# A change to a kernel

A Trainium2 kernel in Tile. Each change is traced through the code before it is run; then its result is given, and at the end why.

## The inputs

From the reference program:

~~~python
D_MODEL = 1024
BATCH = 1
SEQ = 512
DEPTH = 1
S5_WIDTH = D_MODEL // 2
S5_GROUP_SIZE = 16
S5_GROUPS = S5_WIDTH // S5_GROUP_SIZE
S5_STATE = 64
S5_DT_MIN = 1e-3
S5_DT_MAX = 1e-1
POOL_WIDTH = D_MODEL // 2
POOL_WINDOWS = (2, 4, 8, 16)
POOL_GROUP_SIZE = POOL_WIDTH // len(POOL_WINDOWS)
ATTN_HEADS = 16
HEAD_DIM = 64
ATTN_WIDTH = ATTN_HEADS * HEAD_DIM
ATTN_PATTERNS = ((128, 1), (512, 4), (2048, 16))
ATTN_BLOCK = 64
N_BRANCHES = 3
IN_WIDTH = S5_WIDTH + POOL_WIDTH + 3 * ATTN_WIDTH + N_BRANCHES * D_MODEL
D_FF = 4 * D_MODEL
NORM_EPS = 1e-6
NEG_INF = -1e30
kernel_name = 'hybrid_s5_pool_dilated_attn_encoder'
_drawn_inputs = setup_inputs
def setup_inputs(seed: int = 0) -> dict:
    key = jax.random.key(seed)
    ks = jax.random.split(key, 24)
    f32 = jnp.float32
    def nrm(k, shape, scale):
        return jax.random.normal(k, shape, f32) * scale
    G, N, P = S5_GROUPS, S5_STATE, S5_GROUP_SIZE
    n_idx = jnp.arange(N, dtype=f32)
    return {
        'x': nrm(ks[0], (BATCH, SEQ, D_MODEL), 1.0),
        'norm_mix': 1.0 + nrm(ks[1], (DEPTH, D_MODEL), 0.02),
        'w_in': nrm(ks[2], (DEPTH, D_MODEL, IN_WIDTH), D_MODEL ** -0.5),
        's5_lam_re': -0.5 + nrm(ks[3], (DEPTH, 2, G, N), 0.01),
        's5_lam_im': math.pi * n_idx + nrm(ks[4], (DEPTH, 2, G, N), 0.01),
        's5_log_dt': jax.random.uniform(ks[5], (DEPTH, 2, G), f32, math.log(S5_DT_MIN), math.log(S5_DT_MAX)),
        's5_b_re': nrm(ks[6], (DEPTH, 2, G, N, P), (2 * P) ** -0.5),
        's5_b_im': nrm(ks[7], (DEPTH, 2, G, N, P), (2 * P) ** -0.5),
        's5_c_re': nrm(ks[8], (DEPTH, 2, G, P, N), N ** -0.5),
        's5_c_im': nrm(ks[9], (DEPTH, 2, G, P, N), N ** -0.5),
        's5_d': nrm(ks[10], (DEPTH, S5_WIDTH), 1.0),
        's5_w_glu': nrm(ks[11], (DEPTH, S5_WIDTH, S5_WIDTH), S5_WIDTH ** -0.5),
        'pool_w': nrm(ks[12], (DEPTH, len(POOL_WINDOWS), POOL_GROUP_SIZE, POOL_GROUP_SIZE), POOL_GROUP_SIZE ** -0.5),
        'pool_scale': 1.0 + nrm(ks[13], (DEPTH, POOL_WIDTH), 0.1),
        'w_branch_s5': nrm(ks[14], (DEPTH, S5_WIDTH, D_MODEL), S5_WIDTH ** -0.5),
        'w_branch_pool': nrm(ks[15], (DEPTH, POOL_WIDTH, D_MODEL), POOL_WIDTH ** -0.5),
        'w_branch_attn': nrm(ks[16], (DEPTH, ATTN_WIDTH, D_MODEL), ATTN_WIDTH ** -0.5),
        'w_out': nrm(ks[17], (DEPTH, D_MODEL, D_MODEL), D_MODEL ** -0.5),
        'norm_mlp': 1.0 + nrm(ks[18], (DEPTH, D_MODEL), 0.02),
        'w_up': nrm(ks[19], (DEPTH, D_MODEL, D_FF), D_MODEL ** -0.5),
        'w_down': nrm(ks[20], (DEPTH, D_FF, D_MODEL), D_FF ** -0.5),
        'norm_final': 1.0 + nrm(ks[21], (D_MODEL,), 0.02),
    }
def setup_inputs(seed=0):
    import zlib
    import numpy as np
    out = dict(_drawn_inputs(seed))
    spreads = {}
    factors = {'norm_mix': 4.517,
     's5_lam_re': 8.0,
     's5_b_re': 3.334,
     's5_b_im': 3.39,
     's5_c_re': 3.368,
     's5_c_im': 3.361,
     'norm_mlp': 3.419,
     'norm_final': 2.757}
    for name, (base, spread) in spreads.items():
        noise = np.random.default_rng([zlib.crc32(name.encode()), seed]).standard_normal(out[name].shape)
        drawn = base * np.exp(spread * noise) if base else spread * noise
        out[name] = jnp.asarray(drawn.astype(out[name].dtype))
    for name, factor in factors.items():
        out[name] = (out[name] * factor).astype(out[name].dtype)
    return out
~~~

## The kernel

This version passes the check below. Parts that the changes do not touch are left out, as marked.

~~~python
from contextlib import ExitStack
import numpy as np
import concourse.bass as bass
import concourse.tile as tile
from concourse import mybir
from concourse._compat import with_exitstack
F32 = mybir.dt.float32
F32R = mybir.dt.float32r
I32 = mybir.dt.int32
BF16 = mybir.dt.bfloat16
AF = mybir.ActivationFunctionType
ALU = mybir.AluOpType
PSUM = bass.MemoryType.PSUM
MUL, ADD, SUB = ALU.mult, ALU.add, ALU.subtract
L = 512
D = 1024
H = 16
EPS = 1e-6
MAGIC = 12582912.0
LOG2E = 1.4426950408889634
LN2_HI = 0.693359375
LN2_LO = -2.12194440054690583e-4
TWO_PI_A = 6.28125
TWO_PI_B = 0.0019350051879882812
TWO_PI_C = 3.0199157e-07
INV_2PI = 0.15915494309189535
PI = 3.1415925
GELU_C = 0.7978845608028654
NZ = 42
NRAW = 3
NWARM = 8
PACE = 0.35
PREP_WAIT = 16
SPLIT_AT = 2
W_DELAY = 2
V_STEP, M_STEP = 3, 2
V_UNIT = 6
GLU_WAIT, Y_WAIT = 14, 16
H_FROM, H_STEP = 12, 4
def ap(t, off, dims):
    return bass.AP(t.tensor, t.offset + off, dims)
def part(t):
    return list(t.ap[0])
@with_exitstack
def trunk(ctx: ExitStack, tc: tile.TileContext, a: dict, out):
    nc = tc.nc
    VE, SE, GE, TE, SP = nc.vector, nc.scalar, nc.gpsimd, nc.tensor, nc.sync
    ctx.enter_context(tc.manual_schedule())
    def pool(name, bufs=1, **kw):
        return ctx.enter_context(tc.tile_pool(name=name, bufs=bufs, reuse_waits="tile", **kw))
    def fr(t):
        return t.bitcast(F32)
    const = pool("const")
    gv_p = pool("gv")
    small = pool("small", 24)
    xT_p = pool("xT")
    raw_p = pool("raw", NRAW)
    w_p = pool("w", 2)
    z_p = pool("z", NZ)
    ps_p = pool("ps", 8, space=PSUM)
    def z(dt=F32, n=512):
        t = z_p.tile([128, 512], dt, tag="z", name="z")
        return t if n == 512 else t[:, 0:n]
    def zr():
        return z(F32R)
    def ps():
        return ps_p.tile([128, 512], F32, tag="ps", name="ps")
    def sm(n=1):
        t = small.tile([128, 4], F32, tag="sm", name="sm")
        return t[:, 0:n]
    def raw():
        return raw_p.tile([128, 1024], F32, tag="raw", name="raw")
    def copy(eng, o, i, scale=1.0):
        if eng is SE:
            SE.activation(out=o, in_=i, func=AF.Copy, scale=scale)
        elif scale != 1.0:
            eng.tensor_scalar(out=o, in0=i, scalar1=scale, scalar2=1.0, op0=MUL, op1=MUL)
        else:
            eng.tensor_copy(out=o, in_=i)
    def tt(o, i, j, op, eng=None):
        (eng or VE).tensor_tensor(out=o, in0=i, in1=j, op=op)
    def stt(o, i, s, j, op0, op1):
        VE.scalar_tensor_tensor(out=o, in0=i, scalar=s, in1=j, op0=op0, op1=op1)
    def ts(o, i, s1, s2, op0, op1, eng=None):
        (eng or VE).tensor_scalar(out=o, in0=i, scalar1=s1, scalar2=s2, op0=op0, op1=op1)
    def split(h, l, src, scale=1.0, he=None, le=None):
        copy(he or SE, h, src, scale)
        if scale != 1.0:
            stt(l, src, scale, fr(h), MUL, SUB)
        else:
            tt(l, src, fr(h), SUB, le)
    def mm3(o, wh, wl, xh, xl, first, last):
        TE.matmul(o, wh, xh, start=first, stop=False)
        TE.matmul(o, wh, xl, start=False, stop=False)
        TE.matmul(o, wl, xh, start=False, stop=last)
    clock = [0, 0]
    put_off = []
    background = []
    def later(n, f):
        clock[1] += 1
        put_off.append((clock[0] + n, clock[1], f))
    def tick():
        clock[0] += 1
        due = sorted(x for x in put_off if x[0] <= clock[0])
        if due:
            put_off[:] = [x for x in put_off if x[0] > clock[0]]
            for _, _, f in due:
                f()
        for b in background:
            if b[0] <= clock[0]:
                try:
                    b[0] = clock[0] + (next(b[1]) or 1)
                except StopIteration:
                    b[0] = None
        background[:] = [b for b in background if b[0] is not None]
    def start(gen):
        background.append([clock[0] + 1, gen])
    def finish():
        while background:
            tick()
    def run(qs):
        for q in qs:
            q()
            tick()
# ... lines 125 to 127 left out
    def add_piece(src, kind="w"):
        pieces.append((src, kind))
        return len(pieces) - 1
    def raw_to(i):
        while state["raw"] <= min(i, len(pieces) - 1):
            k = state["raw"]
            src = pieces[k][0]
            A, B = src.shape[1], src.shape[2]
            r = raw()[:, 0:A * B].rearrange("p (a b) -> p a b", a=A)
            SP.dma_start(out=r, in_=src)
            raws[k] = r
            state["raw"] += 1
    def split_ops():
# ... lines 141 to 143 left out
        A, B = src.shape[1], src.shape[2]
        box = {}
        he = VE if i == 0 else SE
        def high():
            r = box["r"] = raws.pop(i)
            if kind == "z":
                box["h"] = [zr() for _ in range(A)]
                box["l"] = [zr() for _ in range(A)]
                for k in range(A):
                    copy(SE, box["h"][k], r[:, k])
            else:
                h = w_p.tile([128, 1024], F32R, tag="wh", name="wh")[:, 0:A * B].rearrange("p (a b) -> p a b", a=A)
                copy(he, h, r)
                box["h3"] = h
                box["h"] = [h[:, k] for k in range(A)]
        def low():
            r = box["r"]
            if kind == "z":
                for k in range(A):
                    tt(box["l"][k], r[:, k], fr(box["h"][k]), SUB)
            else:
                l = w_p.tile([128, 1024], F32R, tag="wl", name="wl")[:, 0:A * B].rearrange("p (a b) -> p a b", a=A)
                tt(l, r, fr(box["h3"]), SUB)
                box["l"] = [l[:, k] for k in range(A)]
            splits[i] = (box["h"], box["l"])
            raw_to(i + NRAW)
        return high, low
    def split_now(n=1):
        for _ in range(n):
            for f in split_ops():
                f()
    def use(i):
        j = i + 1
        while j < len(pieces) - 1 and pieces[j][1] == "z":
            j += 1
        d = SPLIT_AT
        while state["split"] <= min(j, len(pieces) - 1):
            hi, lo = split_ops()
            later(d, hi)
            later(d + 1, lo)
            d += 3
        return splits[i]
    def cols(w, c0, n=128):
        return w[:, c0:c0 + n].rearrange("(k p) f -> p k f", p=128)
    def rows(w, k0, nk, c0, n=512):
        return w[k0 * 128:(k0 + nk) * 128, c0:c0 + n].rearrange("(k p) f -> p k f", p=128)
    w_in, w_out, w_up, w_down = a["w_in"], a["w_out"], a["w_up"], a["w_down"]
    C_POOL, C_Q, C_K, C_V, C_G = 512, 1024, 2048, 3072, 4096
    P_v = [[add_piece(rows(w_in, k, n, C_V + 512 * hf)) for k, n in (((0, 1), (1, 1)) if hf == 0 else ((0, 2),)) + ((2, 2), (4, 2), (6, 2))]
           for hf in range(2)]
    P_s5 = [add_piece(cols(w_in, 128 * j)) for j in range(3)]
    P_qk = []
    for i in range(8):
        if i == 1:
            P_s5.append(add_piece(cols(w_in, 384)))
        P_qk.append((add_piece(cols(w_in, C_K + 128 * i)), add_piece(cols(w_in, C_Q + 128 * i))))
    P_pool = [add_piece(cols(w_in, C_POOL + 128 * j)) for j in range(4)]
    P_c1 = [(add_piece(cols(w_in, C_G + 2048 + 128 * m)), add_piece(cols(a["w_branch_attn"], 128 * m))) for m in range(8)]
    P_c2, P_c3 = [], []
    for lst, off, w in ((P_c2, 1024, a["w_branch_pool"]), (P_c3, 0, a["w_branch_s5"])):
        for m in range(0, 8, 2):
            g = [add_piece(cols(w_in, C_G + off + 128 * (m + i))) for i in range(2)]
            lst.append((g, add_piece(cols(w, 128 * m, 256))))
    P_wo = [[], []]
    for i in range(4):
        for hf in range(2):
            P_wo[hf].append(add_piece(rows(w_out, 2 * i, 2, 512 * hf), "wz"[hf]))
    P_up, P_dn = [], []
    for g in range(4):
        P_up.append([add_piece(cols(w_up, 1024 * g + 128 * m)) for m in range(8)])
        P_dn.append([[], []])
        for x in range(8):
            i, hf = (x // 2, x % 2) if g == 3 else (x % 4, x // 4)
            P_dn[g][hf].append(add_piece(rows(w_down, 8 * g + 2 * i, 2, 512 * hf), "wz"[hf] if g == 3 else "w"))
    ident = const.tile([128, 128], F32, name="ident")
    mhalf = const.tile([128, 1], F32, name="mhalf")
    GE.memset(mhalf, -0.5)
    def gvec(name):
        g = gv_p.tile([128, D], F32, tag="g", name="g")
        SP.dma_start(out=g, in_=ap(a[name], 0, [[0, 128], [1, D]]))
        return g
    def to_feature(src, hT, lT, t):
        for q in range(2):
            p = ps()
            p3 = p.rearrange("p (k t) -> p k t", k=4)
            for k in range(4):
                TE.transpose(p3[:, k], src[:, (4 * q + k) * 128:(4 * q + k + 1) * 128], ident)
            o = (slice(None), slice(4 * q, 4 * q + 4), slice(t * 128, t * 128 + 128))
            split(hT[o], lT[o], p3)
    right1 = tc.alloc_tile_pool(name="s5", bufs=1, side="right", reuse_waits="tile")
    prep_p = tc.alloc_tile_pool(name="prep", bufs=1, side="right", reuse_waits="tile")
    XS = right1.tile([128, 64, 2, 2, 16], F32, name="XS")
    Ud = tc.dram_tile([512, 512], F32, name="Ud")
    Fd = tc.dram_tile([2, 8, 4, 2, 512], F32, name="Fd")
    Kd = tc.dram_tile([512, 240], F32, name="Kd")
    gT = const.tile([128, 8], F32, name="gT")
    xT, xg_h, xg_l = {}, {}, {}
    def load_xT(k):
        xT[k] = z()
        SP.dma_start(out=xT[k], in_=a["xT"][128 * k:128 * k + 128, :])
    def split_xT(k):
        h, l = xg_h[k], xg_l[k] = zr(), zr()
        g = gT[:, k:k + 1]
        SE.activation(out=h, in_=xT[k], func=AF.Copy, scale=g)
        stt(l, xT[k], g, fr(h), MUL, SUB)
    tl0 = const.tile([128, 1], F32, name="tl0")
    SE.activation(out=tl0, in_=mhalf, func=AF.Sin)
    warm = const.tile([128, 512], BF16, name="warm")
    VE.memset(warm, 0.0)
    wp = ps()
    for _ in range(NWARM):
        TE.matmul(wp, warm[:, 0:128], warm, start=True, stop=True)
    load_xT(0)
    raw_to(0)
    SP.dma_start(out=gT, in_=a["norm_mix"])
    raw_to(1)
    load_xT(1)
    raw_to(2)
    for k in range(2, 8):
        load_xT(k)
    SP.dma_start(out=ident, in_=a["ident"])
    split_now()
    split_xT(0)
    split_now()
    split_xT(1)
    rows_ss = const.tile([128, 2, 4], F32, name="rows_ss")
    rows_rs = const.tile([128, 4], F32, name="rows_rs")
    R = prep_p.tile([128, 512], F32, name="R")
    ones = prep_p.tile([128, 128], F32, name="ones")
    VE.memset(ones, 1.0)
    xh_ = xT_p.tile([128, 8, L], F32R, tag="h", name="xh")
    xl_ = xT_p.tile([128, 8, L], F32R, tag="l", name="xl")
    xT_h, xT_l = [xh_[:, k] for k in range(8)], [xl_[:, k] for k in range(8)]
    def norm1():
# ... lines 278 to 288 left out
        s2 = sm(4)
        tt(s2, rows_ss[:, 0], rows_ss[:, 1], ADD, GE)
        ts(s2, s2, 1.0 / D, EPS, MUL, ADD, GE)
        mh4 = mhalf.to_broadcast([128, 4])
        tt(rows_rs, s2, mh4, ALU.pow, GE)
        yield 3
        rb = z()
        for t in range(4):
            ts(rb[:, t * 128:t * 128 + 128], ones, rows_rs[:, t:t + 1], 1.0, MUL, MUL)
        yield 2
        p = ps()
        for t in range(4):
            o = slice(t * 128, t * 128 + 128)
            TE.transpose(p[:, o], rb[:, o], ident)
        yield 1
        copy(SE, R, p)
        yield 1
        for k in range(8):
            tt(xT[k], xT[k], R, MUL, GE)
            yield 2
            g = gT[:, k:k + 1]
            SE.activation(out=xT_h[k], in_=xT[k], func=AF.Copy, scale=g)
            stt(xT_l[k], xT[k], g, fr(xT_h[k]), MUL, SUB)
    vt = [[None] * 2 for _ in range(4)]
    def v_evac(t, hf, p):
        vt[t][hf] = z()
        SE.activation(out=vt[t][hf], in_=p, func=AF.Copy, scale=rows_rs[:, t:t + 1])
    def tokmajor(P, lhs_h, lhs_l, ahead=None):
        acc = [ps() for _ in range(4)]
        ks = [(pi, i) for pi in P for i in range(pieces[pi][0].shape[1])]
        for k, (pi, i) in enumerate(ks):
# ... lines 320 to 323 left out
            for t in range(4):
                o = slice(t * 128, t * 128 + 128)
                mm3(acc[t], lhs_h[k][:, o], lhs_l[k][:, o], hs[i], ls[i], k == 0, k == len(ks) - 1)
                tick()
        return acc
    def v_ahead(k):
        if k < 6:
            later(1, lambda: split_xT(k + 2))
        if k == 1:
            start(norm1())
    s5c = []
    def s5_prep():
        ops = []
        def rec(cost, f):
            ops.append((cost, f))
        def pause(n):
            ops.append((None, n))
        def ts_(o, i, s1, s2, op0, op1, c=0.2):
            rec(c, lambda: ts(o, i, s1, s2, op0, op1))
        def stt_(o, i, s, j, op0, op1):
            rec(0.22, lambda: stt(o, i, s, j, op0, op1))
        def tt_(o, i, j, op, c=0.22):
            rec(c, lambda: tt(o, i, j, op))
        def cp_(o, i, c=0.2):
            rec(c, lambda: VE.tensor_copy(out=o, in_=i))
        def dma_(o, i):
            rec(0.0, lambda: SP.dma_start(out=o, in_=i))
        def set_(o, v):
            rec(0.1, lambda: VE.memset(o, v))
        lre = prep_p.tile([64, 64], F32, name="lre")
        lim = prep_p.tile([64, 64], F32, name="lim")
        ldt = prep_p.tile([64, 1], F32, name="ldt")
# ... lines 356 to 360 left out
        def tl(n=64):
            cnt[0] += 1
            return prep_p.tile([64, n], F32, name=f"sp{cnt[0]}")
        def neg(o, i, c=0.2):
            ts_(o, i, -1.0, 1.0, MUL, MUL, c)
        def rnd(o, i, mul, add=0.0):
            ts_(o, i, mul, add, MUL, ADD)
            ts_(o, o, MAGIC, -MAGIC, ADD, ADD)
        def exp_to(o, x, n):
# ... lines 370 to 379 left out
            ki = prep_p.tile([64, n], I32, name=f"ki{n}")
# ... lines 381 to 402 left out
        P = prep_p.tile([64, 9, 2, 64], F32, name="P")
# ... lines 404 to 407 left out
        m2 = prep_p.tile([64, 8, 2, 64], F32, name="m2")
        m3 = prep_p.tile([64, 8, 2, 64], F32, name="m3")
        sg = prep_p.tile([64, 2, 64], F32, name="sg")
        def cmul(dst, e0, n, br, bi, add=True):
            neg(sg[:, 0], bi)
            cp_(sg[:, 1], bi)
            sw = P[:, e0, 1]
            sw = ap(sw, 0, [part(sw), [128, n], [-64, 2], [1, 64]])
            c = 0.1 + 0.14 * n
            tt_(m2[:, :n], sw, ap(sg, 0, [part(sg), [0, n], [64, 2], [1, 64]]), MUL, c)
            tt_(dst, P[:, e0:e0 + n], ap(br, 0, [part(br), [0, n], [0, 2], [1, 64]]), MUL, c)
            if add:
                tt_(dst, dst, m2[:, :n], ADD, c)
# ... lines 421 to 435 left out
        tt_(t4, am, lim, MUL)
        tt_(t3, t3, t4, SUB)
        tt_(fim, t3, den, MUL)
        Fw = prep_p.tile([64, 8, 2, 64], F32, name="Fw")
        cmul(m3, 1, 8, fre, fim, False)
        tt_(Fw[32:64], m3[32:64], m2[32:64], ADD, 1.1)
        rv = Fw[0:32, 7]
# ... lines 443 to 447 left out
        PT = []
# ... lines 449 to 453 left out
        ff = prep_p.tile([64, 2, 2, 64], F32, name="ff")
# ... lines 455 to 459 left out
        for dd in range(2):
            for i, (x1, x2) in enumerate((("s5_bn_re", "s5_bn_im"), ("s5_bn_im", "s5_bn_re"))):
                o = slice(i * 64, i * 64 + 64)
                dma_(bs[dd][0][o], a[x1][dd])
                dma_(bs[dd][1][o], a[x2][dd])
        fs = prep_p.tile([128, 2, 64], F32, name="fs")
        A8 = right1.tile([128, 2, 2, 2, 16], F32, name="A8")
        Bb = right1.tile([128, 65, 16], F32, name="Bb")
        box = {}
        def tr(i):
            tp = box[i] = ps().rearrange("p (e g) -> p e g", e=8)
            for e in range(8):
                TE.transpose(tp[:, e], pv[i][:, e].rearrange("p r n -> p (r n)"), ident[0:64, 0:64])
        def tr2():
            tp = box[2] = ps().rearrange("p (e g) -> p e g", e=8)
            for i in range(2):
                TE.transpose(tp[:, i], ff[:, i].rearrange("p r n -> p (r n)"), ident[0:64, 0:64])
            TE.transpose(tp[:, 2], P[:, 8].rearrange("p r n -> p (r n)"), ident[0:64, 0:64])
        def ev(i):
            o, tp = PT[i], box[i]
            VE.tensor_copy(out=o[:, :, 0], in_=tp[:, :, 0:32])
            src = tp[:, 7, 32:64]
            VE.tensor_copy(out=o[:, :, 1], in_=ap(src, 0, [part(src), [-64, 8], [1, 32]]))
        def ev2():
            tp = box[2]
            VE.tensor_copy(out=fs, in_=tp[:, 0:2])
            for gp in range(2):
                o = slice(gp * 64, gp * 64 + 64)
                for ri in range(2):
                    src = tp[ri * 64:ri * 64 + 64, 2]
# ... lines 490 to 498 left out
        for i in range(2):
            PT.append(right1.tile([128, 8, 2, 32], F32, name=f"PT{i}"))
# ... lines 501 to 509 left out
            def bq(i):
                t = fs[:, i, 32 * dd:32 * dd + 32]
                return ap(t, 0, [part(t), [1, 32], [0, 16]])
# ... lines 513 to 526 left out
                spent = 0.0
                yield
    def unit_quanta(pi, hT, lT, done, ks=range(8), sub=None):
        box = {}
        q = []
        n = len(ks)
        def quantum(i):
            if i == 0:
                box["w"] = use(pi)
                box["p"] = ps()
            hs, ls = box["w"]
            wh, wl = hs[i], ls[i]
            if sub is not None:
                wh, wl = wh[:, sub], wl[:, sub]
            mm3(box["p"], wh, wl, hT[ks[i]], lT[ks[i]], i == 0, i == n - 1)
            if i == n - 1:
                done(box["p"])
        return [lambda i=i: quantum(i) for i in range(n)]
    acc0 = tokmajor(P_v[0], xg_h, xg_l, v_ahead)
    for t in range(4):
        later(1 + t, lambda t=t: v_evac(t, 0, acc0[t]))
    start(s5_prep())
    acc = tokmajor(P_v[1], xg_h, xg_l)
    for t in range(4):
        later(1 + t, lambda t=t: v_evac(t, 1, acc[t]))
    def s5_u_done(j):
        def f(up):
            us = z().rearrange("p (s c) -> p s c", s=8)
            copy(SE, us.rearrange("p s c -> p c s"), up.rearrange("p (c s) -> p c s", s=8))
            SP.dma_start(out=Ud[128 * j:128 * j + 128, :], in_=us.rearrange("p s c -> p (s c)"))
        return f
    def load_U(j):
        U = z().rearrange("p (g c) -> p g c", g=8)
        for s in range(8):
            SP.dma_start(
                out=U[16 * s:16 * s + 16],
                in_=ap(Ud, 128 * j * 512 + s * 64, [[512, 16], [16 * 512, 8], [1, 64]]),
            )
        return U
    for j in range(3):
        run(unit_quanta(P_s5[j], xT_h, xT_l, s5_u_done(j)))
    qst, khh, kll, T_t = {}, {}, {}, {}
    def k_done(i):
        def f(p):
            def part_(b):
                h = 2 * i + b
                u, o = slice(64 * b, 64 * b + 64), slice(64 - 64 * b, 128 - 64 * b)
                kh = khh[h] = zr()
                kll[h] = kl[u]
                copy(SE, kh[u], p[u])
                copy(SE, kh[o], p[u])
                later(1, lambda: tt(kl[u], p[u], fr(kh[u]), SUB))
            kl = zr()
            part_(0)
            later(2, lambda: part_(1))
        return f
    def q_done(i):
        def f(p):
            def part_(b):
                h = 2 * i + b
                u, o = slice(64 * b, 64 * b + 64), slice(64 - 64 * b, 128 - 64 * b)
                qs = qst[h] = zr()
                copy(SE, qs[u], p[u], 0.125)
                stt(qs[o], p[u], 0.125, fr(qs[u]), MUL, SUB)
            part_(0)
            later(2, lambda: part_(1))
        return f
    def load_T(h):
        t = att_p.tile([128, 896], F32, tag="T", name="T", bufs=2)
        SP.dma_start(out=t, in_=a["ttab"][h])
        T_t[h] = t
    probs = {}
    mx, den = {}, {}
    def s_quantum(h, t):
        def f():
            if t == 0:
                mx[h], den[h] = sm(4), sm(4)
                probs[h] = []
            p = ps()
            lh = qst[h][:, t * 128:t * 128 + 128]
            u = slice(64 * (h % 2), 64 * (h % 2) + 64)
            TE.matmul(p, lh, khh[h], start=True, stop=False)
            TE.matmul(p, lh[u], kll[h], start=False, stop=True)
            s = att_p.tile([128, 512], F32, tag="S", name="S", bufs=12)
            o = 384 - 128 * t
            VE.tensor_tensor_reduce(out=s, in0=p, in1=T_t[h][:, o:o + 512], scale=1.0, scalar=-3e38,
                                    op0=ADD, op1=ALU.max, accum_out=mx[h][:, t:t + 1])
            probs[h].append(s)
            nm = sm()
            ts(nm, mx[h][:, t:t + 1], -1.0, 1.0, MUL, MUL)
            def ex():
                SE.activation(out=s, in_=s, func=AF.Exp, bias=nm, accum_out=den[h][:, t:t + 1])
            def norm():
                rd = sm(4)
                VE.reciprocal(out=rd, in_=den[h])
                for i in range(4):
                    ts(probs[h][i], probs[h][i], rd[:, i:i + 1], 1.0, MUL, MUL, GE)
            later(1, ex)
            if t == 3:
                later(4, norm)
        return f
    pts = {}
    evac_i = [0]
    def t_quantum(h, kt):
        def f():
            p = ps()
            for t in range(4):
                TE.transpose(p[:, t * 128:t * 128 + 128], probs[h][t][:, kt * 128:kt * 128 + 128], ident)
            o = z()
            copy(VE if evac_i[0] % 4 == 3 else SE, o, p)
            evac_i[0] += 1
            pts[h, kt] = o
        return f
    yT_h, yT_l = {}, {}
    avp = {}
    def av_quantum(i, kt):
        def f():
            if kt == 0:
                avp[i] = ps()
            for b in range(2):
                h = 2 * i + b
                c = h % 8 * 64
                TE.matmul(avp[i][64 * b:64 * b + 64], vt[kt][h // 8][:, c:c + 64], pts[h, kt],
                          start=kt == 0, stop=kt == 3)
            if kt == 3:
                h, l = yT_h[i], yT_l[i] = zr(), zr()
                copy(SE, h, avp[i])
                later(1, lambda: tt(l, avp[i], fr(h), SUB))
        return f
    def s5_W_load(j, d):
        F, B = [z(), z()], [z(), z()]
        for ri in range(2):
            SP.dma_start(out=F[ri], in_=ap(Fd, ri * 32768 + d * 2048 + j * 512, [[4096, 8], [0, 16], [1, 512]]))
            SP.dma_start(out=B[ri], in_=ap(a[("s5_bq_re", "s5_bq_im")[ri]], (j * 2 + d) * 8192, [[0, 8], [512, 16], [1, 512]]))
        return F, B
    def s5_S(j, d, W, U):
        def f():
            p = ps()
            sp = p.rearrange("p (r g c) -> p r g c", r=2, g=4)
            for ri in range(2):
                for gp in range(4):
                    for gpar in range(2):
                        g = 2 * gp + gpar
                        TE.matmul(sp[64 * gpar:64 * gpar + 64, ri, gp], W[ri][:, 64 * g:64 * g + 64], U[:, g],
                                  start=True, stop=True)
            copy(VE, XS[:, :, :, d, 4 * j:4 * j + 4].rearrange("p c r g -> p r g c"), sp)
        return f
    def s5_scan():
        X = XS[:, 0]
        p0 = part(X)
        st = right1.tile([128, 2, 2, 2, 2, 16], F32, name="st")
        def at(c, rev=False):
            dstep = 16 + 64 * (63 - 2 * c)
            if rev:
                return ap(X, c * 64 + 32, [p0, [-32, 2], [dstep, 2], [1, 16]])
            return ap(X, c * 64, [p0, [32, 2], [dstep, 2], [1, 16]])
        def step(i):
            b = i % 2
            tt(st[:, b, 0], at(i - 1), A8[:, 0], MUL, GE)
            tt(st[:, b, 1], at(i - 1, True), A8[:, 1], MUL, GE)
            tt(st[:, b, 0], st[:, b, 0], st[:, b, 1], ADD, GE)
            tt(at(i), at(i), st[:, b, 0], ADD, GE)
        for i in range(1, 64):
            step(i)
            yield 2 if i <= 40 else 3
    upool = []
    def pool_u_done(g):
        def f(p):
            upool.append(z())
            copy(SE, upool[g], p)
        return f
    ypool_h, ypool_l = {}, {}
    def pool_gen():
        for g in range(4):
            yield from pool_mix(g)
    def pool_mix(g):
        u = pl_p.tile([128, 528], F32, tag="u", name="u", bufs=1)
        VE.memset(u[:, 0:8], 0.0)
        VE.memset(u[:, 520:528], 0.0)
        copy(SE, u[:, 8:520], upool[g])
        yield 2
        cur, n = u, 528
        sh = 1
        for lev in range(g + 1):
            nn = n - sh
            nx = pl_p.tile([128, 528], F32, tag="ua", name="ua", bufs=2)
# ... lines 713 to 719 left out
        o = pl_p.tile([128, 512], F32, tag="po", name="po", bufs=1)
        stt(o, cur[:, s0:s0 + 512], 1.0 / win, u[:, 8:520], MUL, SUB)
        yield 2
        for x0, n in ((0, left), (512 - right, right)):
            if n:
                e = pl_p.tile([128, 8], F32, tag="e", name="e", bufs=2)
                e = e[:, 0:n]
                c = 0 if x0 == 0 else 8
                tt(e, cur[:, s0 + x0:s0 + x0 + n], icnt[:, g, c:c + n], MUL)
                tt(o[:, x0:x0 + n], e, u[:, 8 + x0:8 + x0 + n], SUB)
        yield 2
        h, l = zr(), zr()
        split(h, l, o)
        yield 3
        p = ps()
        mm3(p, pw_h[:, g], pw_l[:, g], h, l, True, True)
        yield 1
        y = z()
        ts(y, p, psc[:, g:g + 1], 1.0, MUL, MUL)
        ypool_h[g] = pl_p.tile([128, 512], F32R, name=f"yph{g}")
        ypool_l[g] = pl_p.tile([128, 512], F32R, name=f"ypl{g}")
# ... lines 741 to 743 left out
    def W_load(b):
        if 0 <= b < 8:
            if b % 2 == 0:
                Ut[b // 2] = load_U(b // 2)
            FB[b] = s5_W_load(b // 2, b % 2)
    def W_mm(b):
        if 0 <= b < 8:
            s5_S(b // 2, b % 2, Wt.pop(b), Ut[b // 2])()
    def W_gen(b):
        F, B = FB.pop(b)
        W = Wt[b] = [z(), z()]
        t = [z(), z()]
        tt(t[0], F[1], B[1], MUL, GE)
        tt(t[1], F[1], B[0], MUL, GE)
        yield 2
        tt(W[0], F[0], B[0], MUL)
        yield 2
        tt(W[0], W[0], t[0], SUB)
        yield 2
        tt(W[1], F[0], B[1], MUL)
        yield 2
        tt(W[1], W[1], t[1], ADD)
    def W_ops(b):
        if 0 <= b < 8:
            start(W_gen(b))
    run(unit_quanta(P_qk[0][0], xT_h, xT_l, k_done(0)))
    run(unit_quanta(P_qk[0][1], xT_h, xT_l, q_done(0)))
    qs = unit_quanta(P_s5[3], xT_h, xT_l, s5_u_done(3))
    run(qs[:4])
    finish()
    PT, Bb, A8 = s5c
    prep_p.release()
    att_p = tc.alloc_tile_pool(name="att", bufs=1, side="right", reuse_waits="tile")
    load_T(0)
    load_T(1)
    run(qs[4:])
    for i in range(9):
        main = []
        if i < 7:
            main += unit_quanta(P_qk[i + 1][0], xT_h, xT_l, k_done(i + 1))
            main += unit_quanta(P_qk[i + 1][1], xT_h, xT_l, q_done(i + 1))
        else:
            for g in (0, 1) if i == 7 else (2, 3):
                main += unit_quanta(P_pool[g], xT_h, xT_l, pool_u_done(g))
        for s in range(8):
            if s % 4 == 0:
                W_load(2 * i + s // 4 + 1 - W_DELAY)
                W_ops(2 * i + s // 4 - W_DELAY)
            if 2 * i + s // 4 == 8 + W_DELAY and s % 4 == 3:
                start(s5_scan())
            if i >= 1:
                if s in (6, 7):
                    av_quantum(i - 1, s - 6)()
                t_quantum(2 * (i - 1) + s // 4, s % 4)()
            if i >= 2 and s < 2:
                av_quantum(i - 2, s + 2)()
            main[2 * s]()
            tick()
            main[2 * s + 1]()
            if i < 8:
                s_quantum(2 * i + s // 4, s % 4)()
                if s in (3, 7) and 2 * i + 2 + s // 4 < H:
                    load_T(2 * i + 2 + s // 4)
            if s in (2, 6):
                W_mm(2 * i + s // 4 - 1 - W_DELAY)
            tick()
    av_quantum(7, 2)()
    av_quantum(7, 3)()
    att_p.release()
    pl_p = tc.alloc_tile_pool(name="pl", bufs=1, side="right", reuse_waits="tile")
    icnt = pl_p.tile([128, 4, 16], F32, name="icnt")
    SP.dma_start(out=icnt, in_=ap(a["icnt"], 0, [[0, 128], [16, 4], [1, 16]]))
    psc = pl_p.tile([128, 4], F32, name="psc")
    SP.dma_start(out=psc, in_=a["pool_scale"])
    pwr = pl_p.tile([128, 4, 128], F32, name="pwr")
    SP.dma_start(out=pwr, in_=a["pool_w"].rearrange("g c d -> c g d"))
    pw_h = pl_p.tile([128, 4, 128], F32R, name="pw_h")
    pw_l = pl_p.tile([128, 4, 128], F32R, name="pw_l")
    split(pw_h, pw_l, pwr)
    start(pool_gen())
    acc = {}
    def gate(pi):
        box = {}
        def done(p):
            box["th"] = z()
            SE.activation(out=box["th"], in_=p, func=AF.Tanh, scale=0.5)
        return box, unit_quanta(pi, xT_h, xT_l, done)
    def branch_done(box, m, stage):
        def f(p):
            if stage == 0:
                acc[m] = z()
                stt(acc[m], box["th"], 1.0, p, ADD, MUL)
                return
            t = box["th"]
            stt(t, t, 1.0, p, ADD, MUL)
            if stage == 1:
                tt(acc[m], acc[m], t, ADD, GE)
            else:
                tt(acc[m], acc[m], t, ADD)
                h, l = mT_h[m], mT_l[m] = zr(), zr()
                def fin():
                    copy(SE, h, acc[m], 0.5)
                    later(1, lambda: stt(l, acc[m], 0.5, fr(h), MUL, SUB))
                later(1, fin)
        return f
    mT_h, mT_l = {}, {}
    Yv, YT = {}, {}
    Vld = {}
    def V_load(j):
        C = []
        for nm in ("s5_cn_re", "s5_cn_im"):
            c = z(n=256)
            for half in range(2):
                SP.dma_start(out=c[half * 64:half * 64 + 64], in_=a[nm][j])
            C.append(c)
        Vld[j] = (C, load_U(j))
    def s5_V(j):
        VT, M, X2 = {}, {}, {}
        C, U = Vld.pop(j)
        if j < 3:
            V_load(j + 1)
        for d in range(2):
            X2[d] = z().rearrange("p (g c) -> p g c", g=8)
            VE.memset(X2[d][:, :, 0 if d == 0 else 63:1 if d == 0 else 64], 0.0)
            for gq in range(2):
                def pb(i):
                    x = PT[i][:, 0, d, 8 * j + 4 * gq:8 * j + 4 * gq + 1]
                    return ap(x, 0, [part(x), [1, 4], [64, 8], [0, 16]])
                def cb(c):
                    x = c[:, (d * 8 + 4 * gq) * 16:(d * 8 + 4 * gq) * 16 + 1]
                    return ap(x, 0, [part(x), [16, 4], [0, 8], [1, 16]])
                t, v = z(), z()
                v4 = lambda x: x.rearrange("p (g t q) -> p g t q", g=4, t=8)
                tt(v4(t), cb(C[1]), pb(1), MUL, GE)
                tt(v4(v), cb(C[0]), pb(0), MUL)
                for gpar in range(2):
                    i_ = XS[64 * gpar:64 * gpar + 64, :, gq, d, 4 * j:4 * j + 4].rearrange("p c g -> p g c")
                    o = X2[d][64 * gq:64 * gq + 64, gpar:8:2]
                    if d == 0:
                        copy(SE, o[:, :, 1:64], i_[:, :, 0:63])
                    else:
                        copy(SE, o[:, :, 0:63], i_[:, :, 1:64])
                yield V_STEP
                tt(v, v, t, ADD)
                VT[d, gq] = v.rearrange("p (g x) -> p g x", g=4)
                yield M_STEP
        def kq():
            p = ps()
            kp = p.rearrange("p (g d x) -> p g d x", g=2, d=2)
            for gq in range(2):
                for d in range(2):
                    for gi in range(4):
                        dgi = d * 32 + 8 * j + 4 * gq + gi
                        TE.matmul(kp[32 * gi:32 * gi + 32, gq, d], Bb[:, dgi:dgi + 2].rearrange("p g q -> p (g q)"),
                                  VT[d, gq][:, gi], start=True, stop=True)
            Kw = z(n=480).rearrange("p (g x) -> p g x", g=2)
            copy(SE, Kw[:, :, 0:128], kp[:, :, 1])
            copy(SE, Kw[:, :, 128:240], kp[:, :, 0, 16:128])
            tt(Kw[:, :, 112:128], kp[:, :, 0, 0:16], Kw[:, :, 112:128], ADD)
            for gq in range(2):
# ... lines 904 to 916 left out
        def yq():
            p = ps()
            yp = p.rearrange("p (g x) -> p g x", g=4)
            for gp in range(4):
                for w in range(3):
                    for gpar in range(2):
                        g = 2 * gp + gpar
                        gq, gi = g // 4, g % 4
                        if w == 0:
                            lh, rh = U[:, g], M[gq][:, gi]
                        else:
                            lh, rh = X2[w - 1][:, g], VT[w - 1, gq][:, gi]
                        TE.matmul(yp[64 * gpar:64 * gpar + 64, gp], lh, rh, start=w == 0, stop=w == 2)
            b = j // 2
            if j % 2 == 0:
                Yv[b] = [z().rearrange("p (t g q) -> p t g q", t=4, g=8) for _ in range(2)]
            for th in range(2):
                copy(SE, Yv[b][th][:, :, 4 * (j % 2):4 * (j % 2) + 4].rearrange("p t g q -> p g t q"),
                     yp.rearrange("p g (t q) -> p g t q", t=8)[:, :, 4 * th:4 * th + 4])
        vq[j] = (kq, yq)
    dgs = const.tile([128, 8], F32, name="dgs")
    i16 = const.tile([128, 16], F32, name="i16")
# ... lines 939 to 941 left out
    def s5_yT(b):
        for gpar in range(2):
            YT[2 * b + gpar] = z()
        for th in range(2):
            p = ps()
            tp = p.rearrange("p (t a c) -> p t a c", t=4, a=2)
            for t in range(4):
                TE.transpose(p[:, t * 128:t * 128 + 128], Yv[b][th][:, t].rearrange("p g q -> p (g q)"), ident)
            yield 1
            for gpar in range(2):
                o = YT[2 * b + gpar].rearrange("p (c t) -> p t c", t=8)
                copy(VE, o[:, 4 * th:4 * th + 4], tp[:, :, gpar])
        xs = (2 * b, 2 * b + 1)
        ts_ = {x: z() for x in xs}
# ... lines 956 to 971 left out
        for x in xs:
            Y_h[x], Y_l[x] = zr(), zr()
            split(Y_h[x], Y_l[x], Y2[x])
    glu_w = {}
    def load_glu():
        for kx in range(4):
            r = z()
            SP.dma_start(out=r, in_=a["w_glu"][128 * kx:128 * kx + 128, :])
            glu_w[kx] = r
        yield GLU_WAIT
        for kx in range(4):
            h, l = zr(), zr()
            split(h, l, glu_w[kx])
            glu_w[kx] = (h, l)
            yield 3
    ys_h, ys_l = {}, {}
    def glu(x):
        p = ps()
        o = slice(128 * x, 128 * x + 128)
        for kx in range(4):
            h, l = glu_w[kx]
            mm3(p, h[:, o], l[:, o], Y_h[kx], Y_l[kx], kx == 0, kx == 3)
        def fin():
            t = z()
            SE.activation(out=t, in_=p, func=AF.Tanh, scale=0.25)
            stt(t, t, 1.0, Y2[x], ADD, MUL)
            ys_h[x], ys_l[x] = zr(), zr()
            later(1, lambda: split(ys_h[x], ys_l[x], t, 0.25))
        later(1, fin)
    vq = {}
    def s5_script():
# ... lines 1003 to 1031 left out
    for m in range(8):
# ... lines 1033 to 1037 left out
        run(qs)
        run(unit_quanta(P_c1[m][1], yT_h, yT_l, branch_done(box, m, 0)))
    for stage, P, yh, yl in ((1, P_c2, ypool_h, ypool_l), (2, P_c3, ys_h, ys_l)):
        for n, (gs, b) in enumerate(P):
            boxes = []
            for pi in gs:
                box, qs = gate(pi)
                boxes.append(box)
                run(qs)
            if stage == 2 and n == 0:
                finish()
            for i, m in enumerate((2 * n, 2 * n + 1)):
                run(unit_quanta(b, yh, yl, branch_done(boxes[i], m, stage), ks=range(4), sub=slice(128 * i, 128 * i + 128)))
    pl_p.release()
    right1.release()
    h_p = tc.alloc_tile_pool(name="h", bufs=1, side="right", reuse_waits="tile")
    h_t = [h_p.tile([128, 1024], F32, name=f"h{t}") for t in range(4)]
    g_mlp = gv_p.tile([128, D], F32, tag="g", name="g")
    for t in range(4):
        later(H_FROM + H_STEP * t, lambda t=t: SP.dma_start(out=h_t[t], in_=a["x"][t * 128:t * 128 + 128, :]))
    later(H_FROM + H_STEP * 4, lambda: SP.dma_start(out=g_mlp, in_=ap(a["norm_mlp"], 0, [[0, 128], [1, D]])))
    def add_h(t, hf, p):
        o = h_t[t][:, 512 * hf:512 * hf + 512]
        tt(o, p, o, ADD)
# ... lines 1062 to 1065 left out
    def add_all(hf, acc):
        for t in range(4):
            later(1 + t, lambda t=t: add_h(t, hf, acc[t]))
    add_all(0, tokmajor(P_wo[0], mh, ml))
    hh_ = xT_p.tile([128, 8, L], F32R, tag="h", name="hh")
    hl_ = xT_p.tile([128, 8, L], F32R, tag="l", name="hl")
    hT_h, hT_l = [hh_[:, k] for k in range(8)], [hl_[:, k] for k in range(8)]
    def tok_inner(P, lh, ll, t, mid=None):
        p = ps()
        o = slice(t * 128, t * 128 + 128)
        for k in range(8):
            hs, ls = splits[P[k // 2]]
            mm3(p, lh[k][:, o], ll[k][:, o], hs[k % 2], ls[k % 2], k == 0, k == 7)
            tick()
            if k == 6 and mid:
                mid()
        return p
    hn_t = {}
    def norm_rows(t, g, o):
        s2 = sm()
        SE.activation(out=o[:, 512:1024], in_=h_t[t][:, 512:1024], func=AF.Square, accum_out=s2)
        ts(s2, s2, ss_t[t], 1.0 / D, ADD, MUL, GE)
        rs = sm()
        tt(rs, s2, mhalf, ALU.pow, GE)
        stt(o, h_t[t], rs, g, MUL, MUL)
    ss_t = {}
    def first_squares(t, o):
        ss_t[t] = sm()
        SE.activation(out=o[:, 0:512], in_=h_t[t][:, 0:512], func=AF.Square, accum_out=ss_t[t])
        ts(ss_t[t], ss_t[t], 1.0, D * EPS, MUL, ADD, GE)
    def hn_tile():
        return h_p.tile([128, 1024], F32, tag="hn", name="hn", bufs=2)
    for t in range(4):
        mid = (lambda: to_feature(hn_t[t - 1], hh_, hl_, t - 1)) if t >= 1 else None
        if t == 2:
            later(0, split_now)
        p = tok_inner(P_wo[1], mh, ml, t, mid)
        hn_t[t] = hn_tile()
# ... lines 1104 to 1107 left out
    def relu2(p, aT_h, aT_l):
        r, h, l = z(), zr(), zr()
        aT_h.append(h)
        aT_l.append(l)
        SE.activation(out=r, in_=p, func=AF.Relu)
        later(1, lambda: tt(r, r, r, MUL))
        later(2, lambda: copy(SE, h, r))
        later(3, lambda: tt(l, r, fr(h), SUB))
    for g in range(4):
        aT_h, aT_l = [], []
        m0 = 0
        if g == 0:
            us = []
            for half in range(2):
                o = slice(256 * half, 256 * half + 256)
                for m in range(2):
                    if half == 0:
                        us.append((splits[P_up[0][0]] if m == 0 else use(P_up[0][1]), ps()))
                    (hs, ls), p = us[m]
                    for k in range(8):
                        mm3(p[:, o], hs[k], ls[k], hT_h[k][:, o], hT_l[k][:, o], k == 0, k == 7)
                        if k % 2 == 1 and half == 1:
                            tick()
                if half == 0:
# ... lines 1132 to 1147 left out
    t, h, o = 3, h_t[3], hn_tile()
    tok = slice(384, 512)
    first_squares(t, o)
    hg = xT_p.tile([128, 8, L], F32, tag="h", name="hg").rearrange("p a b -> p (a b)")[:, 0:1024]
    g32 = hg[:, 768:1024]
    ts(g32, g_fin[:, 768:1024], 32.0, 1.0, MUL, MUL, GE)
    stt(hg[:, 0:512], h[:, 0:512], 32.0, g_fin[:, 0:512], MUL, MUL)
    s2 = sm(2)
    for q in range(2):
        p = ps()
        c, hc = slice(256 * q, 256 * q + 256), slice(512 + 256 * q, 768 + 256 * q)
        for k in range(8):
            hs, ls = splits[P_dn[3][1][k // 2]]
            mm3(p[:, c], aT_h[k][:, tok], aT_l[k][:, tok], hs[k % 2][:, c], ls[k % 2][:, c], k == 0, k == 7)
        tt(h[:, hc], p[:, c], h[:, hc], ADD)
        SE.activation(out=o[:, hc], in_=h[:, hc], func=AF.Square, accum_out=s2[:, q:q + 1])
        if q == 0:
            tt(ss_t[t], ss_t[t], s2[:, 0:1], ADD, GE)
            stt(hg[:, hc], h[:, hc], 32.0, g_fin[:, hc], MUL, MUL)
    rs = sm()
    tt(rs, s2[:, 1:2], ss_t[t], ADD, GE)
    tt(rs, rs, mhalf, ALU.pow, GE)
    stt(o[:, 768:1024], h[:, 768:1024], rs, g32, MUL, MUL)
    SE.activation(out=o[:, 0:512], in_=hg[:, 0:512], func=AF.Copy, scale=rs)
# ... lines 1172 to 1224 left out
def kernel(**inputs):
    import concourse.bacc as _bacc
    from concourse.bass_utils import run_bass_kernel_spmd as _run
    lay = _layout({k: np.asarray(v) for k, v in inputs.items()})
    nc = _bacc.Bacc("TRN2", target_bir_lowering=False, num_devices=1)
    arrays, aps = {}, {}
    for name, arr in lay.items():
        arrays[f"in_{name}_dram"] = arr
        aps[name] = nc.dram_tensor(f"in_{name}_dram", arr.shape, mybir.dt.from_np(arr.dtype), kind="ExternalInput").ap()
    o = nc.dram_tensor("out_0_dram", (L, D), F32, kind="ExternalOutput").ap()
# ... lines 1235 to 1239 left out
~~~

## The check

Each version is built for the chip and then run in the instruction-level simulator with its race detector on. The run must end, and the outputs must be finite and agree with the reference within bounds. A version can fail by a data race, a semaphore race, a deadlock, NaN or inf, wrong values, a read of memory that it has not written, or a refusal by the build. The simulator fills memory that was never written with NaN and refuses most reads of bytes that still belong to an earlier tile. Tile gives a tile its slot at its first write; tiles of one tag take their slots in the order in which the code first writes them, while other ready work may be reordered; a deadlock over slots is found when the kernel is built.

## Change 1, to the kernel above

~~~diff
--- before.py
+++ after.py
@@ -26,7 +26,7 @@
 INV_2PI = 0.15915494309189535
 PI = 3.1415925
 GELU_C = 0.7978845608028654
-NZ = 42
+NZ = 28
 NRAW = 3
 NWARM = 8
 PACE = 0.35
~~~

### Trace

1. The diff has one hunk, `NZ = 42` to `NZ = 28`. It feeds `z_p = pool("z", NZ)`, one tag `"z"` with tiles of [128, 512] F32 (2 KiB per partition). Every `z()`, `zr()` and `z(n=...)` draws on it, among them `xT`, `xg_h/l`, `vt`, `khh`, `kll`, `qst`, `pts`, `yT_h/l`, `acc`, `mT_h/l`, S5 tiles, `relu2` outputs, and the split halves of pieces of kind `"z"`. No shape, index, PSUM bank or instruction changes.

2. Space: the pool shrinks from 42*2 = 84 KiB to 56 KiB per partition. Nothing grows, so this cannot raise a space refusal.

3. Could a smaller ring let a new tile overwrite a live one? Tile gives a slot at the first write and makes that write wait for a release, which depends on all accessors of the old tile. Stale or overwritten data is therefore not the expected result. What remains is whether any moment needs more than 28 tiles before one can be released.

4. First trips. `load_xT` makes 8 tiles and `split_xT` makes 2 per k, so 16 more: 24. `norm1` adds `rb` (25) and `v_evac` for hf 0 adds 4 (29). The `xg` halves stay until `tokmajor(P_v[1], xg_h, xg_l)`, but each `xT[k]` dies after its last read in `norm1`. Is 29 reached? `norm1` runs in the background and part of it is left out, so this place gives no certain overflow.

5. Middle trip, i = 4 in the attention loop. `vt` holds up to 8 (hf 0 is needed until `av_quantum(3, 3)` at i = 5, s = 1). `yT` for pairs 0..2 is 6. `pts` at s = 5 is about 6. `khh/kll/qst` of pair 4 is at least 3, and the k tiles of pair 5 add 3. That is 26. `s5_W_load` allocates `F, B` as 4, `W_gen` adds `W` and `t` as 4, and `load_U` adds 1. About 35 tiles are wanted around here. Some can be delayed without harm, so a cycle is likely but not proved by this count alone.

6. The late attention trip is lighter: at i = 8, s = 5 there are `yT` 14, `vt` 4, `pts` 6 and `upool` 3, which is 27. This place fits.

7. The out projection. `P_wo[hf].append(add_piece(rows(w_out, 2 * i, 2, 512 * hf), "wz"[hf]))` gives the four hf 1 pieces kind `"z"`. `split_ops` with A = 2 makes `[zr() for _ in range(A)]` twice, 4 tiles per piece, 16 in all. `tok_inner(P_wo[1], mh, ml, t, mid)` reads all 16 for each t from 0 to 3. The lines that bind `mh` and `ml` are left out; if they are `mT_h` and `mT_l`, 16 more tiles are live and the need is 32.

8. The last trip avoids that gap. `P_dn[3][1]` also has kind `"wz"[1]`, which is `"z"`. The row pieces have nk = 2, so the four pieces need 4*4 = 16 tiles. `relu2` does `r, h, l = z(), zr(), zr()` and appends h and l; with `aT_h, aT_l = [], []` per g and `aT_h[k]` for k 0..7, that is 16 more.

9. Must all 32 coexist? The closing block runs `for q in range(2)` with `for k in range(8)`: `mm3(p[:, c], aT_h[k][:, tok], aT_l[k][:, tok], hs[k % 2][:, c], ls[k % 2][:, c], ...)`. At q = 0 it reads k = 0..7, so all 8 `aT_h`, all 8 `aT_l`, and the four split pieces must have been written. At q = 1 it reads every one of those 32 tiles again. The earliest release of any of them follows q = 1, k = 0, and that matmul sits behind q = 0, k = 7 on TensorE, since `tc.manual_schedule()` makes each engine issue its instructions in the order in which the kernel wrote them.

10. With 28 slots, the 29th of those first writes waits for a release. Every release waits for the q = 1 matmuls, which wait behind q = 0, which waits for the unwritten tile. The cycle closes with no spare tiles counted, and reordering cannot break it. With 42 slots, 32 plus working tiles such as `r` fit, which agrees with the passing code.

11. Weighing: the cycle in steps 8 to 10 is certain on every schedule, and steps 5 and 7 may meet the same fault earlier. No race, NaN or wrong value comes first, since slot reuse is guarded by waits. The forecast is a deadlock over `z` slots, found when the kernel is built.

Verdict before the run: it deadlocks (chance of passing: 2 in 100).

### Result

The version deadlocked.

~~~text
DeadlockException: Deadlock detected!
Tile z_260 (needed by I-262, InstActivation from kernel.py::247) is waiting for a slot of tag 'z' (without tag= or offset=, a tile's tag is its name) of pool 'z' (bufs=28); all of that tag's slots are held by z_110, z_117, z_121, z_123, z_125, z_127, z_129, z_131, z_140, z_141, z_150, z_151, z_168, z_169, z_184, z_185, z_188, z_190, z_204, z_206, z_214, z_215, z_218, z_220, z_234, z_236, z_244, z_245.
Tile raw_274 (needed by I-275, InstDMACopy from kernel.py::137) is waiting for a slot of tag 'raw' (without tag= or offset=, a tile's tag is its name) of pool 'raw' (bufs=3); all of that tag's slots are held by raw_148, raw_202, raw_232.
If the tiles on a line above must be live at the same time, raise bufs= for their tag or give some of them another tag.
  line 1235, in kernel: with tile.TileContext(nc) as tc:
~~~

## Why change 1 failed

Another version passed the same check. Against the failing version (the hunks that bear on the fault; 6 others are left out):

~~~diff
--- before.py
+++ after.py
@@ -26,7 +26,7 @@
 INV_2PI = 0.15915494309189535
 PI = 3.1415925
 GELU_C = 0.7978845608028654
-NZ = 28
+NZ = 38
 NRAW = 3
 NWARM = 8
 PACE = 0.35
~~~

The `z` pool runs out in the opening block. The 28 holders fit three groups. Eight, z_110 to z_131, are the `xT[k]` loads. Twelve are consecutive pairs (z_140, z_141 up to z_244, z_245), the `xg_h`/`xg_l` halves for k = 0 to 5. The other eight (z_188, z_190 and so on) are likely scratch of `norm1`, whose writing lines are left out. So 8 + 12 + 8 = 28. Counted from the marked left-out lines, kernel.py::247 is the activation in `split_xT`, so after those six pairs z_260 is the high half for k = 6, first written by `SE.activation(out=h, in_=xT[k], func=AF.Copy, scale=g)`.

None can be freed in time. The `xg` halves are read again by `tokmajor(P_v[1], xg_h, xg_l)`, behind the first pass, which needs k = 6. Each `xT[k]` is still needed by `tt(xT[k], xT[k], R, MUL, GE)`. What holds the eight scratch tiles is unprinted. The raw_274 line is likely a consequence.

The rule, from the message and Tile's slot handling, is that once all slots of its tag are held, a tile gets one only when an earlier one is released. `NZ = 38` adds ten slots, curing the shortage, since the passing build finishes. The kernel with `NZ = 42` was protected by its spare slots.

On a chip. The build stops while the instructions are being ordered, so no program exists and nothing reaches a chip.

The trace in hindsight. The forecast was right, but the trace proved it at another place: steps 8 to 10 put the cycle in the closing block, while the build stopped in the opening one. That closing count recounts correctly (16 `aT` halves plus 16 split halves, 32 against 28), but the build never got that far, so it is not run; 38 slots cover those 32 in the passing version.

Step 4 is false in "this place gives no certain overflow". The pool was full at 28 with six split pairs written, before `rb` or `v_evac` was counted; the count left out eight further tiles, likely from the left-out lines of `norm1`. Step 7 rested on the unprinted `mh` and `ml`. Step 5's doubt stays open.

To carry over. When a change cuts `bufs` of a shared tag, count the live tiles in every phase, the opening included, and treat a phase whose allocating lines are unprinted as open; one phase whose tiles must all coexist beyond the count already decides a deadlock.
